# A change to a kernel

A Trainium2 kernel in Tile. Each change is traced through the code before it is run; then its result is given, and at the end why.

## The inputs

From the reference program:

~~~python
D_MODEL = 1024
BATCH = 1
SEQ = 2048
DEPTH = 1
DEC_BATCH = 1
DEC_SEQ = 64
PAST_LEN = 1024
CHUNK = 64
N_META = 16
EPS = 1e-6
F32 = jnp.float32
SSD_HEADS = 8
SSD_HEAD_DIM = 64
SSD_INNER = SSD_HEADS * SSD_HEAD_DIM
SSD_GROUPS = 2
SSD_STATE = 128
SSD_CONV = 4
SSD_CONV_DIM = SSD_INNER + 2 * SSD_GROUPS * SSD_STATE
SSD_IN = SSD_INNER + SSD_CONV_DIM + SSD_HEADS
RW_HEADS = 8
RW_HEAD_DIM = 64
RW_DIM = RW_HEADS * RW_HEAD_DIM
RW_DECAY_LORA = 64
RW_A_LORA = 64
RW_GATE_LORA = 128
RW_IN = 3 * RW_DIM + RW_DECAY_LORA + RW_A_LORA + RW_GATE_LORA
RW_GN_EPS = 64e-5
HG_HEADS = 4
HG_KEY = 128
HG_VAL = 128
HG_KDIM = HG_HEADS * HG_KEY
HG_VDIM = HG_HEADS * HG_VAL
HG_IN = 2 * HG_KDIM + 2 * HG_VDIM
D_MIX = SSD_INNER + RW_DIM + HG_VDIM
N_IN = SSD_IN + RW_IN + HG_IN
D_FF = -(-8 * D_MODEL // (3 * 256)) * 256
EXP_CLAMP = 60.0
kernel_name = 'hymba_ssd_rwkv7_hgrn2_stream_step'
~~~

The reference program's inputs, by name, type and shape:

~~~text
x_prompt: float32 [1, 2048, 1024]
x_sample: float32 [1, 64, 1024]
state_ssm: float32 [1, 1, 8, 64, 128]
state_conv: float32 [1, 1, 3, 1024]
state_rwkv: float32 [1, 1, 8, 64, 64]
state_shift: float32 [1, 1, 1792]
state_hgrn: float32 [1, 1, 4, 128, 128]
meta_tokens: float32 [16, 1024]
norm1_w: float32 [1, 1024]
w_in: float32 [1, 1024, 5384]
conv_w: float32 [1, 4, 1024]
conv_b: float32 [1, 1024]
dt_bias: float32 [1, 8]
a_log: float32 [1, 8]
d_skip: float32 [1, 8]
ssd_norm_w: float32 [1, 512]
rw_mu: float32 [1, 1792]
rw_w0: float32 [1, 512]
rw_w2: float32 [1, 64, 512]
rw_a0: float32 [1, 512]
rw_a2: float32 [1, 64, 512]
rw_g2: float32 [1, 128, 512]
rw_kk: float32 [1, 512]
rw_ka: float32 [1, 512]
rw_rk: float32 [1, 512]
rw_lnx_w: float32 [1, 512]
rw_lnx_b: float32 [1, 512]
hg_lb_logits: float32 [1, 512]
hg_norm_w: float32 [1, 512]
w_out: float32 [1, 1536, 1024]
norm2_w: float32 [1, 1024]
w_gate: float32 [1, 1024, 2816]
w_up: float32 [1, 1024, 2816]
w_down: float32 [1, 2816, 1024]
final_norm_w: float32 [1024]
~~~

## The kernel

This version passes the check below. Parts that the changes do not touch are left out, as marked.

~~~python
import math
from contextlib import ExitStack
import numpy as np
import concourse.bass as bass
import concourse.tile as tile
from concourse import mybir
F32 = mybir.dt.float32
F32R = mybir.dt.float32r
BF16 = mybir.dt.bfloat16
U8 = mybir.dt.uint8
AF = mybir.ActivationFunctionType
ALU = mybir.AluOpType
PSUM = bass.MemoryType.PSUM
DRAM = bass.MemoryType.DRAM
MUL, ADD, SUB, MAX, MIN = ALU.mult, ALU.add, ALU.subtract, ALU.max, ALU.min
P = 128
D = 1024
KD = D // P
DFF = 2816
NFF = DFF // P
NT = 17
LEN = [80] + [128] * 16
CHUNKS = [[0, 1, 2], [3, 4, 5], [6, 7, 8], [9, 10, 11], [12, 13, 14], [15, 16]]
BLOCKS = [[0, 1], [2, 3], [4, 5]]
EARLY = [[0, 1, 2], [3, 4, 5], [6, 7, 8]]
LATE = [[9, 10, 11, 12], [13, 14, 15, 16]]
SUPER = EARLY + LATE
GB, SB_ = 2, 3
RB, WB = 3, 5
HEAD = 4
EPS = 1e-6
CDEC = math.exp(-0.5)
CF = 2
GKS = 1
GLO = 3
URB = 6
RWX, HSX, HSD = 1.08, 1.03, 6.0
COL = 1 / 2360
AHEAD = 4
KOUT = [8, 9, 10, 11, 0, 1, 2, 3, 4, 5, 6, 7]
DB, UB = 1, 5
DSTEP = (-1, 2, 6, 9)
FW = 3
NH = 4
SWITCH = 18
PRE = 3
TAIL = 4
CW = 384
Z0, XBC0, DT0, RW0, HG0 = 0, 512, 1536, 1544, 3336
_CV = {}
_n = 0
for _name, _w in (
    ("convw", 32), ("convb", 8), ("ssdw", 4), ("mu", 14),
    ("kk", 4), ("ka", 4), ("rk", 4), ("lnw", 4), ("lnb", 4), ("lbl", 4), ("hgw", 4),
    ("shift0", 14), ("conv0", 24), ("wa0", 8), ("vmask", 1), ("smask", 1),
):
    _CV[_name] = (_n, _n + _w)
    _n += _w
NCV = _n
NCB = 24
def _bc(ap, dim, n):
    u = ap.unsqueeze(dim)
    shape = list(u.shape)
    shape[dim] = n
    return u.broadcast_to(shape)
def body(tc, A, O, blocks=None, supers=None, dbg=None):
    nc = tc.nc
    V, S, G, T = nc.vector, nc.scalar, nc.gpsimd, nc.tensor
    sbs = BLOCKS if blocks is None else blocks
    supers = SUPER if supers is None else supers
    last_tile = CHUNKS[sbs[-1][-1]][-1]
    es = ExitStack()
    def pool(st, name, bufs=1, **kw):
        return st.enter_context(tc.tile_pool(name=name, bufs=bufs, **kw))
# ... lines 75 to 79 left out
    def mk(p, shape, dt=F32, tag=None, bufs=None):
        uid[0] += 1
        kw = {} if bufs is None else {"bufs": bufs}
        return p.tile(list(shape), dt, tag=tag, name=f"{tag}_{uid[0]}", **kw)
    def const(name, shape, dt=F32, p=None):
        return (p or mc).tile(list(shape), dt, tag=name, name=name)
    def cload(name, shape, src=None, p=None):
        t = const(name, shape, p=p)
        nc.sync.dma_start(t, A[name] if src is None else src)
        return t
    def mm(out, lhsT, rhs, start, stop, more=False):
        return T.matmul(out, lhsT, rhs, start=start, stop=stop, skip_group_check=more)
    def in_turn(ins):
        for a, b in zip(ins, ins[1:]):
            tc.add_manual_dep(b.ins, a.ins.name, mybir.DependencyInfo(
                mybir.DependencyClass.NoSync, mybir.DependencyReason.DATA), reason="in turn")
    flat = lambda ap: ap.rearrange("p a b -> p (a b)")
    by = lambda ap, n: ap.rearrange("p (a b) -> p a b", b=n)
    h64 = lambda ap: by(ap, 64)
    ring = pool(es, "ring")
    gps = pool(es, "gps", space=PSUM)
    mx = pool(stA, "mx", side="right")
    mps = pool(stA, "mps", space=PSUM)
    dtp = pool(stA, "dtp", side="right")
    dst = mk(dtp, [P, CW], tag="dst", bufs=1)
    stG = ExitStack()
    gp = pool(stG, "gp")
    def x_rows(t):
        if t == 0:
            return [(A["x_sample"], 0, 64), (A["meta"], 64, 16)]
        return [(A["x_prompt"][(t - 1) * P:t * P, :], 0, P)]
    def fetch(tiles):
        xs = []
        for t in tiles:
            xt = mk(gp, [P, D], tag="x", bufs=3)
            for src, r0, n in x_rows(t):
                nc.sync.dma_start(xt[r0:r0 + n], src)
            xs.append(xt)
        return xs
    def norm_rows(p, name, tag="nw"):
        w = mk(p, [P, D], tag=tag, bufs=1)
        nc.sync.dma_start(w, A[name].partition_broadcast(P))
        return w
    x0 = fetch(CHUNKS[sbs[0][0]][:1])
    nw1 = norm_rows(gp, "norm1")
    ident = cload("ident", [P, P], p=cst)
    cv = cload("cvec", [P, NCV])
    cb = cload("cbc", [P, NCB], A["cbc"].partition_broadcast(P))
    c = lambda n: cv[:, _CV[n][0]:_CV[n][1]]
    b4 = lambda ap: _bc(ap, 2, P)
    half = const("half", [P, 8], p=cst)
    G.memset(half, -0.5)
    epsk = const("epsk", [P, 1])
    G.memset(epsk, 1e-12)
    rmask = const("rmask", [P, 8, 64], BF16)
    G.memset(rmask, 1.0)
    G.memset(rmask[:, :, 0:1], 0.0)
    Pt = const("Pt", [P, 8, 65])
    G.memset(Pt[:, :, 0:1], 1.0)
    TT = const("TT", [P, 8, 64])
    G.memset(TT, 0.0)
    carry, scarry = const("carry", [P, 14]), const("scarry", [P, 14])
    ccarry, sccarry = const("ccarry", [P, 8, 3]), const("sccarry", [P, 8, 3])
    lb, oml, tmp4, mx4 = (const(n, [P, 4]) for n in ("lb", "oml", "tmp4", "mx4"))
    V.tensor_copy(mx4, c("lbl"))
    V.tensor_tensor(tmp4, c("lbl"), mx4, SUB)
    S.activation(tmp4, tmp4, AF.Exp)
    V.reciprocal(mx4, tmp4)
    V.tensor_tensor(tmp4, tmp4, mx4, MUL)
    V.tensor_tensor(lb, tmp4, tmp4, SUB)
    V.tensor_scalar(oml, lb, -1.0, 1.0, MUL, ADD)
    nea = const("nea", [P, 8])
    S.activation(nea, cb[:, 8:16], AF.Exp)
    V.tensor_scalar(nea, nea, -1.0, None, MUL)
    omu = const("omu", [P, 14])
    V.tensor_scalar(omu, c("mu"), -1.0, 1.0, MUL, ADD)
    cwh = const("cwh", [P, 40])
    V.tensor_scalar(cwh, cv[:, _CV["convw"][0]:_CV["convb"][1]], 0.5, None, MUL)
    kah = const("kah", [P, 4])
    V.tensor_scalar(kah, c("ka"), 0.5, None, MUL)
    wab = const("wab", [P, 8])
    V.tensor_scalar(wab, c("wa0"), 0.5, None, MUL)
    hgwh = const("hgwh", [P, 4])
    V.tensor_scalar(hgwh, c("hgw"), 0.5, None, MUL)
    NG = {"rw": 14, "hg": 20, "ss": 12}
    scr = {(g, ci): dram.tile([P, len(CHUNKS[ci]), n, P], F32, tag=f"{g}{ci}", name=f"{g}{ci}")
           for g, n in NG.items() for ci in range(len(CHUNKS))}
    cscr = [dram.tile([len(ts), 8, P], F32, tag=f"cu{ci}", name=f"cu{ci}") for ci, ts in enumerate(CHUNKS)]
    yscr = [[dram.tile([P, 4, P], F32, tag=f"y{k}_{t}", name=f"y{k}_{t}") for t in range(NT)] for k in range(3)]
    where = {t: (ci, j) for ci, ts in enumerate(CHUNKS) for j, t in enumerate(ts)}
    gbank = lambda: mk(gps, [P, 512], tag="g", bufs=4)
    units = [0]
    split = {}
    def load_unit(src):
        key = str(src)
        wt = mk(ring, [P, 2, 512], F32, tag="w", bufs=WB)
        hi, lo = wt[:, 0].bitcast(F32R), wt[:, 1].bitcast(F32R)
# ... lines 177 to 180 left out
        nc.sync.dma_start(raw, src)
        S.activation(hi, raw, AF.Copy)
        units[0] += 1
        (G if units[0] % 4 < GLO else V).tensor_tensor(lo, raw, wt[:, 0], SUB)
        d = split[key] = dram.tile([P, 2, 512], F32, tag=f"w{units[0]}", name=f"w{units[0]}")
        nc.sync.dma_start(d, wt)
        return hi, lo
    def inv_rms(p, ss, n, w, mult, eps):
        V.tensor_scalar(ss[:n], ss[:n], mult, eps, MUL, ADD)
        rs = mk(p, [P, w], tag=f"rs{w}", bufs=2)
        G.tensor_tensor(rs[:n], ss[:n], half[:n, 0:w], ALU.pow)
        return rs
    def rms_scaled(p, xt, n, wbc, hs, dump=None):
        ss = mk(p, [P, 1], tag="ss", bufs=2)
        if dump is not None:
            S.activation(dump, by(xt[:n], P), AF.Square, accum_out=ss[:n])
        else:
            s2 = mk(p, [P, 2], tag="s2", bufs=2)
            for k4 in range(2):
                S.activation(hs[k4][:n], xt[:n, k4 * 512:k4 * 512 + 512], AF.Square, accum_out=s2[:n, k4:k4 + 1])
            V.tensor_tensor(ss[:n], s2[:n, 0:1], s2[:n, 1:2], ADD)
        rs = inv_rms(p, ss, n, 1, 1.0 / D, EPS)
        for k4 in range(2):
            cs = slice(k4 * 512, k4 * 512 + 512)
            V.scalar_tensor_tensor(hs[k4][:n], xt[:n, cs], rs[:n], wbc[:n, cs], MUL, MUL)
    def transposed(h, k4, n, hi, lo, col, bank):
        pt = by(bank(), P)
        for k in range(4):
            T.transpose(pt[:, k, :n], h[:n, k * P:(k + 1) * P], ident[:n, :n])
        ho, lw = (x[:, 4 * k4:4 * k4 + 4, col:col + n] for x in (hi, lo))
        S.activation(ho, pt[:, :, :n], AF.Copy)
        V.tensor_tensor(lw, pt[:, :, :n], ho.bitcast(F32), SUB)
    def gemm_cm(w, hTs):
        banks = [gbank() for _ in hTs]
        for k0 in range(0, KD, 4):
            hi, lo = load_unit(w[:, k0 * P:(k0 + 4) * P])
            for ps, ((hhi, hlo), n) in zip(banks, hTs):
                for k in range(k0, k0 + 4):
                    wh, wl = (x[:, (k - k0) * P:(k - k0 + 1) * P] for x in (hi, lo))
                    mm(ps[:, :n], wh, hhi[:, k, :n], k == 0, False)
                    mm(ps[:, :n], wh, hlo[:, k, :n], False, False)
                    mm(ps[:, :n], wl, hhi[:, k, :n], False, k == KD - 1)
                yield 12 * n * COL
        return banks
    def gemm_tm(w, hT, tiles):
        banks = [gbank() for _ in tiles]
        for k in range(KD):
            wh, wl = load_unit(w[k * P:(k + 1) * P, :])
            for ps, (o, n) in zip(banks, tiles):
                a, l = (x[:, k, o:o + n] for x in hT)
                mm(ps[:n], a, wh, k == 0, False)
                mm(ps[:n], a, wl, False, False)
                mm(ps[:n], l, wh, False, k == KD - 1)
            yield 3 * len(tiles) * 512 * COL
        return banks
    def gemm_dt(w, hTs):
        banks = [gbank() for _ in hTs]
        raw = mk(ring, [P, 512], tag="raw", bufs=RB)
        nc.sync.dma_start(raw[:, :8 * KD], w)
        wt = by(mk(ring, [P, 2, 512], F32, tag="w", bufs=WB)[:, 0, :16 * KD].bitcast(F32R), 16)
        wr = by(raw[:, :8 * KD], 8)
        S.activation(wt[:, :, 0:8], wr, AF.Copy)
        V.tensor_tensor(wt[:, :, 8:16], wr, wt[:, :, 0:8].bitcast(F32), SUB)
        for ps, ((hhi, hlo), n) in zip(banks, hTs):
            for k in range(KD):
                mm(ps[:16, :n], wt[:, k], hhi[:, k, :n], k == 0, False)
                mm(ps[:16, :n], wt[:, k], hlo[:, k, :n], False, k == KD - 1)
            yield 16 * n * COL
        return banks
    class Chunk:
        def __init__(self, ci):
            self.ci, self.tiles = ci, CHUNKS[ci]
            self.lens = [LEN[t] for t in self.tiles]
            self.N = sum(self.lens)
            self.nt = len(self.tiles)
            self.offs = [sum(self.lens[:i]) for i in range(self.nt)]
            self.first = self.tiles[0] == 0
        def fetch(self):
            self.x = fetch(self.tiles)
        def load(self):
            hi, lo = self.hT = [mk(gp, [P, KD, CW], F32R, tag=tag, bufs=2) for tag in ("hhi", "hlo")]
            hs = [(xt[:, :512], xt[:, 512:]) for xt in self.x]
            for j, n in enumerate(self.lens):
                o = self.offs[j]
                rms_scaled(gp, self.x[j], n, nw1, hs[j], hi[:n, :, o:o + P])
                yield 0.0
                for k4 in range(2):
                    transposed(hs[j][k4], k4, n, hi, lo, o, gbank)
                    yield 0.5
        def store(self, g, ct, st):
            d = scr[g, self.ci]
            if self.first:
                nc.sync.dma_start(d[:, 0, ct, 0:80], st[:, 0:80])
                nc.sync.dma_start(d[:, 1:, ct, :], by(st[:, 80:self.N], P))
            else:
                nc.sync.dma_start(d[:, :, ct, :], by(st[:, :self.N], P))
        def stage(self):
            return mk(gp, [P, CW], tag="stage", bufs=SB_)
        def rw(self, ct, ps):
            N = self.N
            raw = mk(gp, [P, CW + 8], tag="graw", bufs=GB)
            st = self.stage()
            S.activation(st[:, :N], ps[:, :N], AF.Copy, scale=omu[:, ct:ct + 1])
            if self.first:
                G.tensor_copy(raw[:, 0:1], c("shift0")[:, ct:ct + 1])
                G.memset(raw[:, 65:66], 0.0)
                S.activation(raw[:, 1:65], ps[:, 0:64], AF.Copy)
# ... lines 288 to 300 left out
        def hg(self, ct, ps):
            N = self.N
# ... lines 303 to 318 left out
        def rows(self, g, s0, w, fn):
            banks = yield from gemm_tm(w, self.hT, list(zip(self.offs, self.lens)))
            for j, (n, ps) in enumerate(zip(self.lens, banks)):
                for hf in range(2):
                    st = self.stage()[:, :256]
                    if n < P:
                        G.memset(st[64:], 0.0)
                    fn(st[:n], ps[:n, 256 * hf:256 * hf + 256])
                    nc.sync.dma_start(scr[g, self.ci][:, j, s0 + 2 * hf:s0 + 2 * hf + 2, :], by(st, P))
        def v(self):
            return self.rows("hg", 8, A["w_v"], lambda st, ps: S.activation(st, ps, AF.Copy))
        def z(self):
            def gate(st, ps):
                S.activation(st, ps, AF.Tanh, scale=0.5)
                V.scalar_tensor_tensor(st, st, 1.0, ps, ADD, MUL)
            return self.rows("ss", 8, A["w_z"], gate)
        def xb(self, ct, ps):
            N = self.N
            raw = mk(gp, [P, CW + 8], tag="graw", bufs=GB)
            if self.first:
                M = N + 3
                G.tensor_copy(raw[:, 0:3], by(c("conv0"), 3)[:, ct, :])
# ... lines 341 to 344 left out
            else:
                M = N
# ... lines 347 to 364 left out
        def dt(self, ps):
# ... lines 366 to 398 left out
            V.scalar_tensor_tensor(res[:, 0, :nt], pl, 2.0, dx, MUL, ADD)
            if self.first:
                V.tensor_scalar(res[:, 0, 0], res[:, 0, 0], c("vmask"), None, MUL)
            la = res[:, 1]
            V.tensor_tensor(la[:, :nt], res[:, 0, :nt], _bc(nea, 1, nt), MUL)
            j0 = 1 if self.first else 0
            yield
            p1 = gbank()[:, 0:72].rearrange("p (a j h) -> p a j h", a=3, h=8)
            mm(flat(p1[:, 0, j0:nt]), triu, flat(la[:, j0:nt]), True, True)
            mm(flat(p1[:, 1, j0:nt]), ones, flat(la[:, j0:nt]), True, True)
            if self.first:
                mm(p1[:, 0, 0], triu0, la[:, 0], True, True)
                mm(p1[:, 1, 0], blk1, la[:, 0], True, True)
                mm(p1[:, 2, 0], ones[0:64, :], la[0:64, 0], True, True)
            cu = mk(dtp, [P, 3, 8], tag="cu", bufs=4)
            ex = mk(dtp, [P, 3, 3, 8], tag="ex", bufs=4)
            V.tensor_copy(cu[:, :nt], p1[:, 0, :nt])
            V.tensor_copy(ex[:, 0, :nt], p1[:, 0, :nt])
            V.tensor_tensor(ex[:, 1, :nt], p1[:, 1, :nt], cu[:, :nt], SUB)
            V.tensor_copy(ex[:, 2, j0:nt], p1[:, 1, j0:nt])
            if self.first:
                V.tensor_copy(ex[:, 2, 0], p1[:, 2, 0])
            S.activation(ex[:, :, :nt], ex[:, :, :nt], AF.Exp)
            if self.first:
                V.tensor_scalar(ex[:, 0, 0], ex[:, 0, 0], c("smask"), None, MUL)
            yield
            pt = gbank()
            for j in range(nt):
                T.transpose(pt[:8, j * P:(j + 1) * P], cu[:, j], ident)
            S.activation(st[:8, :nt * P], pt[:8, :nt * P], AF.Copy)
            nc.sync.dma_start(cscr[self.ci].rearrange("j h i -> h j i"), by(st[:8, :nt * P], P))
            self.dtres, self.cu, self.ex = res, cu, ex
    chunk = {ci: Chunk(ci) for ci in sum(sbs, [])}
    first = chunk[sbs[0][0]]
    first.x = x0 + fetch(first.tiles[1:])
    def g1(cis, fn, w, cts, after=None):
        for ct in cts:
            banks = yield from gemm_cm(w[ct], [(chunk[ci].hT, chunk[ci].N) for ci in cis])
            for ci, ps in zip(cis, banks):
                getattr(chunk[ci], fn)(ct, ps)
            if after:
                after(ct)
    CB_ = 2
    cbank = lambda: mk(mps, [P, 512], tag="c", bufs=CB_)
    hbank = lambda: mk(mps, [P, 512], tag="h", bufs=1)
    ur = lambda: mk(mx, [P, 512], tag="ur", bufs=URB)
    us = lambda: mk(mx, [P, 512], tag="us", bufs=UB)
    b4k = lambda: mk(mx, [P, 1024], tag="b4k", bufs=3)
    def head_sums(x, y, s):
        V.tensor_tensor(s, x, y, MUL)
        hi, lo = ur().bitcast(F32R), ur().bitcast(F32R)
        S.activation(hi, s, AF.Copy)
        V.tensor_tensor(lo, s, hi.bitcast(F32), SUB)
        yield 2.0
        ps = cbank()
        mm(ps, blk1r, hi, True, False)
        mm(ps, blk1r, lo, False, True)
        return ps
    def rw_mixer(t):
        ci, j = where[t]
        n = LEN[t]
        rin = mk(mx, [P, 14, P], tag="rin", bufs=1)
        if t == 0:
            G.memset(rin[:, :, 80:], 0.0)
# ... lines 463 to 466 left out
        sg = mk(mx, [P, P], tag="sg", bufs=1)
# ... lines 468 to 485 left out
        S.activation(cum, cum, AF.Exp, scale=CDEC)
# ... lines 487 to 492 left out
        S.activation(flat(kp), pss, AF.Ln, bias=epsk)
        S.activation(flat(kp), flat(kp), AF.Exp, scale=-0.5)
# ... lines 495 to 509 left out
        BK = b4k().rearrange("p (a b c) -> p a b c", b=2, c=64)
# ... lines 511 to 513 left out
        L = mk(mx, [P, 2, 8, P], tag="L", bufs=1)
# ... lines 515 to 527 left out
        psc = dram.tile([2, 2, 8, 32, 32], F32, tag="psc", name=f"psc{t}", bufs=2)
# ... lines 529 to 550 left out
        Z = b4k().rearrange("p (c h q) -> p c h q", c=2, q=64)
# ... lines 552 to 565 left out
        psx = dram.tile([32, 32, 32], F32, tag="psx", name=f"psx{t}", bufs=2)
# ... lines 567 to 572 left out
        XA, XT = ur(), ur()
# ... lines 574 to 577 left out
        py = cbank()
# ... lines 579 to 596 left out
        before = []
        for cc in range(2):
# ... lines 599 to 611 left out
            RH = ur()
# ... lines 613 to 643 left out
        streams.append(Stream(rw_tail(t, po, sg, bv), RWX))
    def rw_tail(t, po, sg, bv):
        of = ur()
        os_ = h64(of)
# ... lines 648 to 654 left out
        rs, rs2 = mk(mx, [P, 8], tag="rs8", bufs=1), mk(mx, [P, 8], tag="rs8b", bufs=1)
# ... lines 656 to 674 left out
        ci, j = where[t]
# ... lines 676 to 765 left out
        ss = mk(mx, [P, 4], tag="hss", bufs=1)
# ... lines 767 to 770 left out
        rs = inv_rms(mx, ss, P, 4, 1.0 / P, EPS)
# ... lines 772 to 797 left out
        ci, j = where[t]
# ... lines 799 to 817 left out
        S.activation(dec, dec, AF.Exp, scale=-1.0)
# ... lines 819 to 872 left out
        ss = sm("sss", 2)
        for g in range(2):
            S.activation(yi[:, g * 256:(g + 1) * 256], yb[:, g * 256:(g + 1) * 256], AF.Square, accum_out=ss[:, g:g + 1])
        rs = inv_rms(mx, ss, P, 2, 1.0 / 256, 4 * EPS)
# ... lines 877 to 886 left out
    def hs_mixer(t):
        live = [hg_mixer(t), ss_mixer(t)]
        while live:
            live = [g for g in live if next(g, g) is not g]
            yield HSD
# ... lines 892 to 894 left out
    class Stream:
        def __init__(self, gen, scale):
            self.gen, self.scale, self.t, self.live = gen, scale, now[0], True
        def step(self):
            d = next(self.gen, None)
            if d is None:
                self.live = False
            else:
                self.t = max(self.t, now[0] - 1.0) + d * self.scale
    def mixers(kind, fn):
        for t in range(last_tile + 1):
            while t not in ready[kind]:
                yield 0.5
            yield from fn(t)
    def weave(*gens):
        gens = list(gens)
        while gens:
            for g in list(gens):
                d = next(g, None)
                if d is None:
                    gens.remove(g)
                else:
                    yield d
    def flow(gen):
        for cost in gen:
            now[0] += cost
            for s in list(streams):
                while s.live and s.t <= now[0]:
                    s.step()
            streams[:] = [s for s in streams if s.live]
    def drain(keys):
        while not all(k in done for k in keys):
            for s in list(streams):
                s.step()
            streams[:] = [s for s in streams if s.live]
    ALLY = lambda tiles: [(k, t) for k in range(3) for t in tiles]
    RWA = 64
    flow(first.load())
    triu = cload("triu", [P, P])
    triu0 = cload("triu0", [P, P])
    wa2 = cload("wa2", [P, 512])
    g2 = cload("g2", [P, 512])
    hgm = const("hgm", [P, 6, P], U8)
    raw8 = by(mk(mx, [P, 1024], tag="b4k", bufs=3), P)
    nc.sync.dma_start(raw8[:, 0:6], A["hgmask"])
    nc.sync.dma_start(raw8[:, 6], A["blk1"])
    G.memset(raw8[:, 7], 1.0)
    V.tensor_copy(hgm, raw8[:, 0:6])
    xinit = const("xinit", [P, 8, 32], U8)
    raw_ = mk(mx, [P, 1024], tag="b4k", bufs=3)
    rawx = by(raw_[:, 0:256], 32)
    nc.sync.dma_start(rawx, A["xinit"])
    V.tensor_copy(xinit, rawx)
    rwmask = const("rwmask", [P, P], BF16)
    nc.sync.dma_start(raw_[:, 256:384], A["rwmask"])
    V.tensor_copy(rwmask, raw_[:, 256:384])
    blk1r, onesr = const("blk1r", [P, P], F32R), const("onesr", [P, P], F32R)
    V.tensor_copy(blk1r, raw8[:, 6])
    V.tensor_copy(onesr, raw8[:, 7])
    blk1, ones = blk1r.bitcast(F32), onesr.bitcast(F32)
    Shg, Sss = const("Shg", [P, 4, P]), const("Sss", [P, 512])
    Srw = mk(mx, [P, 4, P], tag="Srw", bufs=3)
    state = [Srw]
    G.memset(Srw, 0.0)
    for e in range(2):
        nc.sync.dma_start(Srw[64 * e:64 * e + 64, :, 64 * e:64 * e + 64], A["rw_s0"][64 * e:64 * e + 64])
    nc.sync.dma_start(Shg, A["hg_s0"])
    nc.sync.dma_start(Sss, A["ss_s0"])
    def projection():
        for si, sb in enumerate(sbs):
            tiles = sum([CHUNKS[ci] for ci in sb], [])
            head = (lambda ci: chunk[ci].v()) if si else (lambda ci: g1([ci], "rw", A["w_rw"], range(HEAD)))
            yield from head(sb[0])
            for ci in sb[1:]:
                if si == 0:
                    chunk[ci].fetch()
                yield from chunk[ci].load()
                yield from head(ci)
            yield from g1(sb, "rw", A["w_rw"], range(0 if si else HEAD, 14))
            ready["rw"] += tiles
            banks = yield from gemm_dt(A["w_dt"], [(chunk[ci].hT, chunk[ci].N) for ci in sb])
            dts = [chunk[ci].dt(ps) for ci, ps in zip(sb, banks)]
            def after(ct):
                if ct in DSTEP:
                    for d in dts:
                        next(d, None)
            after(-1)
            yield from g1(sb, "hg", A["w_hg"], range(12), after)
            yield from g1(sb, "xb", A["w_xb"], range(8))
            nxt = sbs[si + 1] if si + 1 < len(sbs) else []
            if nxt:
                chunk[nxt[0]].fetch()
            if si == 0:
                for ci in sb:
# ... lines 989 to 995 left out
            ready["hs"] += tiles
# ... lines 997 to 1005 left out
    if dbg is not None:
        drain(ALLY(range(last_tile + 1)))
        for k in range(3):
            for ci in sum(sbs, []):
                for t in CHUNKS[ci]:
                    nc.sync.dma_start(dbg["y"][k, t], yscr[k][t])
    def squares(p, xt, n, hf, s2):
        dump = mk(p, [P, 512], tag="w2k", bufs=4)
        S.activation(dump[:n], xt[:, hf * 512:hf * 512 + 512], AF.Square, accum_out=s2[:n, hf:hf + 1])
    def final_norm(p, xt, t, n, fw, queue, s2=None):
        ss = mk(p, [P, 1], tag="ss", bufs=2)
        if s2 is None:
            s2 = mk(p, [P, 2], tag="s2", bufs=2)
            squares(p, xt, n, 0, s2)
        squares(p, xt, n, 1, s2)
        V.tensor_tensor(ss[:n], s2[:n, 0:1], s2[:n, 1:2], ADD)
        rs = inv_rms(p, ss, n, 1, 1.0 / D, EPS)
        for hf in range(2):
            cs = slice(hf * 512, hf * 512 + 512)
            V.scalar_tensor_tensor(xt[:, cs], xt[:, cs], rs[:n], fw[:n, cs], MUL, MUL)
            queue.dma_start(O["y_prompt"][(t - 1) * P:t * P, cs] if t else O["y_sample"][:, cs], xt[:, cs])
    class Ffn:
        def __init__(self, fp, tiles):
            self.fp, self.tiles, self.W = fp, tiles, FW * P
            self.due = None
            self.nt = len(tiles)
            self.lens = [P if t else 64 for t in tiles]
            self.N = sum(self.lens)
            self.offs = [sum(self.lens[:i]) for i in range(self.nt)]
        def w2k(self):
            return mk(self.fp, [P, 512], tag="w2k", bufs=4)
        def hl(self, p, tag, n, bufs=1):
            return [mk(p, [P, n, self.W], F32R, tag=tag + x, bufs=bufs) for x in ("hi", "lo")]
        def rows(self, m, hl, k0, yr=None):
            for i, t in enumerate(self.tiles):
                yr = yr or mk(self.fp, [P, 4, P], tag="yr", bufs=2)
                nc.sync.dma_start(yr, yscr[m][t])
                hi, lo = (x[:, k0:k0 + 4, i * P:i * P + P] for x in hl)
                S.activation(hi, yr, AF.Copy)
                V.tensor_tensor(lo, yr, hi.bitcast(F32), SUB)
                yr = None
        def start(self):
            yr = mk(self.fp, [P, 4, P], tag="yr", bufs=2)
            self.y3 = self.hl(self.fp, "y3", 4)
            self.rows(2, self.y3, 0, yr)
# ... lines 1051 to 1060 left out
            def scaled(i):
                hs[i] = self.w2k(), self.w2k()
                rms_scaled(fp, acc[:, i, :], self.lens[i], nw, hs[i])
            def add(i):
                n = self.lens[i]
                V.tensor_tensor(acc[:n, i, cs], banks[i][:n], acc[:n, i, cs], ADD)
            def mms(i, k, wh, wl):
                yh, yl = (ya[0][:, k], ya[1][:, k]) if k < 8 else (y3[0][:, k - 8], y3[1][:, k - 8])
                ti = slice(i * P, i * P + P)
                mm(banks[i], yh[:, ti], wh, k == KOUT[0], False)
                mm(banks[i], yh[:, ti], wl, False, False)
                mm(banks[i], yl[:, ti], wh, False, k == KOUT[-1])
# ... lines 1073 to 1098 left out
        def ffn(self, fa, fb):
            NS = slice(0, self.N)
# ... lines 1101 to 1115 left out
        def rest(self):
            f0, mhi, mlo = self.due
            fw = norm_rows(self.fp, "fw")
            wds = [self.down_units(f0, hf) for hf in range(2)]
            for i in range(self.nt):
                for hf in range(2):
                    self.down_tile(i, hf, mhi, mlo, wds[hf])
                    yield 3 * CF * 512 * COL
                self.final(i, fw)
        def down(self, f0, mhi, mlo):
            for hf in range(2):
                wds = self.down_units(f0, hf)
                for i in range(self.nt):
                    self.down_tile(i, hf, mhi, mlo, wds)
                    yield 3 * CF * 512 * COL
        def down_units(self, f0, hf):
            return [load_unit(A["w_down"][f * P:(f + 1) * P, hf * 512:hf * 512 + 512]) for f in range(f0, f0 + CF)]
        def down_tile(self, i, hf, mhi, mlo, wds):
            o, n, cs = self.offs[i], self.lens[i], slice(hf * 512, hf * 512 + 512)
            ps = gbank()
            for f, (hi, lo) in enumerate(wds):
                a, l = mhi[:, f, o:o + P], mlo[:, f, o:o + P]
                mm(ps, a, hi, f == 0, False)
                mm(ps, a, lo, False, False)
                mm(ps, l, hi, False, f == CF - 1)
            V.tensor_tensor(self.acc[:n, i, cs], ps[:n], self.acc[:n, i, cs], ADD)
        def final(self, i, fw):
            t, n = self.tiles[i], self.lens[i]
            final_norm(self.fp, self.acc[:n, i, :], t, n, fw, G)
    if supers:
# ... lines 1146 to 1165 left out
        def t_sums(key, q, queue):
            def ld(n):
                r = mk(ring, [P, 512], tag="raw", bufs=RB)
                queue.dma_start(r, q[n])
                return r
            def st(n, r):
                d = tdram[key, n] = dram.tile([P, 512], F32, tag=f"{key}{n}", name=f"{key}{n}")
                G.dma_start(d, r)
# ... lines 1174 to 1184 left out
        def quarters(key, kk):
            if key in ("w_gate", "w_up"):
                return [A[key][2 * kk + f][:, h * 512:h * 512 + 512] for h in range(2) for f in range(2)]
            if key == "wo":
                k = kk // 2 * 4 + kk % 2
                return [A["w_out"][d, k + 2 * h] for h in range(2) for d in range(2)]
            return [A["w_down"][(2 * kk + h) * P:(2 * kk + h + 1) * P, d * 512:d * 512 + 512] for h in range(2) for d in range(2)]
        def prep_sums():
            for key, kks in (("wo", (4, 5, 0, 1, 2, 3)), ("w_gate", range(PRE)), ("w_up", range(PRE))):
                for kk in kks:
                    t_sums(f"{key}{kk}", quarters(key, kk), nc.sync)
                    yield 35.0
        def parts(raw):
            wt = mk(ring, [P, 2, 512], F32, tag="w", bufs=WB)
            hi, lo = wt[:, 0].bitcast(F32R), wt[:, 1].bitcast(F32R)
            S.activation(hi, raw, AF.Copy)
            V.tensor_tensor(lo, raw, wt[:, 0], SUB)
            return hi, lo
        def b_part(key, kk, n):
            if n[0] == "b":
                return load_unit(quarters(key, kk)[("b11", "b12", "b21", "b22").index(n)])
            raw = mk(ring, [P, 512], tag="raw", bufs=RB)
            nc.sync.dma_start(raw, tdram[f"{key}{kk}", n])
            return parts(raw)
        PRODS = [("a11", "b11", 0, True, (0, 0)), ("s3", "t3", 1, True, (1, 1)), ("s2", "t2", 0, False, (1, 0)),
# ... lines 1210 to 1219 left out
                def mms(j, kk, op, wu):
                    (ah, al), (wh, wl) = op, wu
                    js = slice(j * P, j * P + P)
                    mm(ps[j], ah[:, js], wh, fresh and kk == order[0], False, not fresh)
                    mm(ps[j], ah[:, js], wl, False, False, not fresh)
                    mm(ps[j], al[:, js], wh, False, kk == order[-1], not fresh)
# ... lines 1226 to 1247 left out
        def op_tile(tag="op"):
            if tag == "op":
                opn[0] += 1
                p, tag, bufs = (lq, "op", 3) if opn[0] % 4 else (lqx, "opx", 1)
            else:
                p, bufs = lqa, 3
            o = mk(p, [P, 2, 4, 512], F32, tag=tag, bufs=bufs)
            return o[:, 0].bitcast(F32R), o[:, 1].bitcast(F32R)
        def to_parts(hi, lo, src):
            S.activation(hi, src, AF.Copy)
            V.tensor_tensor(lo, src, hi.bitcast(F32), SUB)
        tile_of = lambda h, j: LATE[h][j]
        xs2 = [[dram.tile([P, D], F32, tag=f"xs{h}{j}", name=f"xs{h}{j}") for j in range(NH)] for h in range(2)]
# ... lines 1261 to 1279 left out
        lo_ = pool(stO, "lo", reuse_waits="tile")
# ... lines 1281 to 1288 left out
        hs = {}
# ... lines 1290 to 1308 left out
        def scaled(h, j):
            hs[h, j] = [mk(lo_, [P, 512], tag="w2k", bufs=4) for _ in range(2)]
            rms_scaled(lo_, acc[h][j], P, nw, hs[h, j])
            G.dma_start(xs2[h][j], acc[h][j])
        def turned(h, j, k4):
            pt = by(ybank(), P)
            for k in range(4):
                T.transpose(pt[:, k, :], hs[h, j][k4][:, k * P:(k + 1) * P], ident)
            return pt
        hop = {}
        def second_rows(a):
            if a == "s1":
                for j in range(2):
                    scaled(1, j)
# ... lines 1323 to 1358 left out
        msc = {(n, g): dram.tile([P, 4, 512], F32, tag=f"m{n}{g}", name=f"m{n}{g}") for n, *_ in PRODS for g in range(3)}
        def columns(key, i):
            q = dict(zip(("b11", "b12", "b21", "b22"), quarters(key, i)))
            raw = {}
            if i >= PRE:
# ... lines 1364 to 1371 left out
                raw = {"t3": b22, "t1": b12, "t2": b11, "t4": b21}
            def prod(ps, a, b, first=True):
                hi, lo = parts(raw[b]) if b in raw else b_part(key, i, b)
                ah, al = hop[a]
                for k in range(4):
                    wh, wl = (x[:, k * P:(k + 1) * P] for x in (hi, lo))
                    mm(ps, wh, ah[:, k], first and k == 0, False, not first)
                    mm(ps, wh, al[:, k], False, False, not first)
                    mm(ps, wl, ah[:, k], False, k == 3, not first)
            def copy(tag, ps, bufs):
                r = mk(lc if tag[1] == "2" else lp, [P, 512], tag=tag, bufs=bufs)
                with tc.high_priority() if i < PRE else ExitStack():
                    S.activation(r, ps, AF.Copy)
                return r
            add = lambda r, ps: V.tensor_tensor(r, ps, r, ADD)
            pre = i < PRE
            def second(first):
                nonlocal x, c21, c22
                if first:
                    y = xbank() if pre else ybank()
                    prod(y, "a22", "t4")
                    c21 = copy("c21", y, 6)
                else:
                    x = xbank()
                    prod(x, "s1", "t1")
                    c22 = copy("c22", x, 4)
# ... lines 1398 to 1423 left out
            def __init__(self, i):
                self.i, self.gens, self.out = i, [columns("w_gate", i), columns("w_up", i)], [None, None]
            def step(self):
                for n, g in enumerate(self.gens):
                    try:
                        next(g)
                    except StopIteration as e:
                        self.out[n] = e.value
# ... lines 1432 to 1464 left out
        def m_group(name, kks):
            n = len(kks)
            hi, lo = op_tile()
            for a in range(0, n, 2):
                w = min(2, n - a)
                raw = mk(lm, [P, 2, 512], tag="mraw", bufs=3)
                nc.sync.dma_start(raw[:, :w], msc[name, kks[0] // 4][:, a:a + w])
                to_parts(hi[:, a:a + w], lo[:, a:a + w], raw[:, :w])
            return [(hi[:, i], lo[:, i]) for i in range(n)]
        ahead_ = m_group("a11", range(4))
        sq = [mk(l2, [P, 2], tag="sq", bufs=NH) for _ in range(NH)]
        def rows_done(a):
            for j in range(NH):
                if a == "s1":
                    final_norm(l2, acc[1][j], tile_of(1, j), P, fw, G)
                elif a == "a12":
                    squares(l2, acc[0][j], P, 0, sq[j])
# ... lines 1482 to 1492 left out
        stA.close()
    es.close()
def _chan(a):
    a = a.reshape(-1, a.shape[-1] // P, P)
    return a.transpose(2, 0, 1).reshape(P, -1)
def _cm_units(w, cols):
    w = w[:, cols[0]:cols[1]]
    n = w.shape[1] // P
    return np.ascontiguousarray(w.reshape(KD, P, n, P).transpose(2, 1, 0, 3).reshape(n, P, KD * P))
def _tm_units(w, ku, kt=KD):
    n = w.shape[1]
    return np.ascontiguousarray(w.reshape(kt // ku, ku, P, n).transpose(0, 2, 1, 3).reshape(kt // ku, P, ku * n))
def prep(inp):
    g = {k: np.asarray(v) for k, v in inp.items()}
    f4 = np.float32
    A = {}
    w = g["w_in"][0]
    A["x_prompt"] = g["x_prompt"][0]
    A["x_sample"] = g["x_sample"][0]
    A["meta"] = g["meta_tokens"]
    A["w_rw"] = _cm_units(w, (RW0, RW0 + 1792))
    A["w_hg"] = np.concatenate([_cm_units(w, (HG0, HG0 + 1024)), _cm_units(w, (HG0 + 1536, HG0 + 2048))])
    A["w_v"] = w[:, HG0 + 1024:HG0 + 1536]
    A["w_xb"] = _cm_units(w, (XBC0, XBC0 + 1024))
    A["w_z"] = w[:, Z0:Z0 + 512]
    A["w_dt"] = w[:, DT0:DT0 + 8].reshape(KD, P, 8).transpose(1, 0, 2).reshape(P, KD * 8)
    wo = g["w_out"][0]
    A["w_out"] = np.stack([wo[:, 512 * i:512 * i + 512].reshape(12, P, 512) for i in range(2)])
    A["w_gate"] = _cm_units(g["w_gate"][0], (0, DFF))
    A["w_up"] = _cm_units(g["w_up"][0], (0, DFF))
    A["w_down"] = g["w_down"][0]
    A["fw"] = g["final_norm_w"].reshape(1, D)
    A["norm1"], A["norm2"] = g["norm1_w"].reshape(1, D), g["norm2_w"].reshape(1, D)
    rowi = np.arange(P)
    vec = {
        "convw": g["conv_w"][0], "convb": g["conv_b"],
        "ssdw": g["ssd_norm_w"], "mu": g["rw_mu"], "kk": g["rw_kk"], "ka": g["rw_ka"], "rk": g["rw_rk"],
        "lnw": g["rw_lnx_w"], "lnb": g["rw_lnx_b"], "lbl": g["hg_lb_logits"], "hgw": g["hg_norm_w"],
        "shift0": g["state_shift"][0],
    }
    cols = [_chan(vec[n]) if n in vec else None for n in _CV]
    names = list(_CV)
    cols[names.index("conv0")] = g["state_conv"][0, 0].reshape(3, 8, P).transpose(2, 1, 0).reshape(P, 24)
    cols[names.index("wa0")] = np.concatenate([_chan(g["rw_w0"]), _chan(g["rw_a0"])], axis=1)
    cols[names.index("vmask")] = (rowi < 80).astype(f4).reshape(P, 1)
    cols[names.index("smask")] = (rowi < 64).astype(f4).reshape(P, 1)
    A["cvec"] = np.concatenate(cols, axis=1)
    A["cbc"] = np.concatenate([g["dt_bias"][0], g["a_log"][0], g["d_skip"][0]]).reshape(1, NCB)
    A["wa2"] = np.concatenate([g["rw_w2"][0], g["rw_a2"][0]], axis=0)
    A["g2"] = g["rw_g2"][0]
    A["rw_s0"] = g["state_rwkv"][0, 0].reshape(4, 2, 64, 64).transpose(1, 3, 0, 2).reshape(P, 4, 64)
    A["hg_s0"] = g["state_hgrn"][0, 0].transpose(1, 0, 2)
    A["ss_s0"] = g["state_ssm"][0, 0].transpose(2, 0, 1).reshape(P, 512)
    A["ident"] = np.eye(P, dtype=f4)
    s, t = rowi[:, None], rowi[None, :]
    A["rwmask"] = np.where(t >= 64, (t % 64) > (s % 64), (t % 64) >= (s % 64)).astype(f4)
    A["triu"] = (t >= s).astype(f4)
    A["triu0"] = ((t >= s) & (t // 64 == s // 64)).astype(f4)
    A["blk1"] = (t // 64 == s // 64).astype(f4)
    A["xinit"] = (4 * np.arange(8)[None, :, None] + (rowi // 32)[:, None, None] == np.arange(32)[None, None, :]).astype(f4)
    hm = [((s // (2 * b) == t // (2 * b)) & (s // b % 2 == 0) & (t // b % 2 == 1)) for b in (1, 2, 4, 8, 16, 32, 64)]
    hm = [hm[0], hm[1] & (s % 2 == 0), hm[1] & (s % 2 == 1), hm[2], hm[3] | hm[4] | hm[5] | hm[6], hm[3] | hm[4] | hm[5]]
    A["hgmask"] = np.stack(hm, axis=1).astype(f4)
    return {k: np.ascontiguousarray(v) for k, v in A.items()}
OUTS = {
    "y_prompt": (2048, D), "y_sample": (64, D),
# ... lines 1559 to 1561 left out
def post(r):
    def states(p):
        ssm = r[p + "_ssm"].reshape(P, 8, 64).transpose(1, 2, 0)
        conv = r[p + "_conv"].transpose(2, 1, 0).reshape(3, 1024)
        rw = r[p + "_rwkv"].reshape(2, 64, 4, 64).transpose(2, 0, 3, 1).reshape(8, 64, 64)
        sh = r[p + "_shift"].transpose(1, 0).reshape(1792)
        return tuple(np.ascontiguousarray(a)[None, None] for a in (ssm, conv, rw, sh, r[p + "_hgrn"]))
    return (r["y_prompt"][None], r["y_sample"][None]) + states("p") + states("s")
def kernel(**inputs):
    import concourse.bacc as _bacc
    from concourse.bass_utils import run_bass_kernel_spmd as _run
    arrays = prep(inputs)
    nc = _bacc.Bacc("TRN2", target_bir_lowering=False, num_devices=1)
    A = {n: nc.dram_tensor("in_" + n, a.shape, mybir.dt.from_np(a.dtype), kind="ExternalInput").ap()
         for n, a in arrays.items()}
    O = {n: nc.dram_tensor("out_" + n, s, F32, kind="ExternalOutput").ap() for n, s in OUTS.items()}
    with tile.TileContext(nc, schedule_with_timeline_sim=True) as tc:
        body(tc, A, O)
    r = _run(nc, [{"in_" + n: a for n, a in arrays.items()}], core_ids=[0])
    return post({n: r.results[0]["out_" + n] for n in OUTS})
~~~

## The check

Each version is built for the chip and then run in the instruction-level simulator with its race detector on. The run must end, and the outputs must be finite and agree with the reference within bounds. A version can fail by a data race, a semaphore race, a deadlock, NaN or inf, wrong values, a read of memory that it has not written, or a refusal by the build. The simulator fills memory that was never written with NaN and refuses most reads of bytes that still belong to an earlier tile. Tile gives a tile its slot at its first write; tiles of one tag take their slots in the order in which the code first writes them, while other ready work may be reordered; a deadlock over slots is found when the kernel is built.

## Change 1, to the kernel above

~~~diff
--- before.py
+++ after.py
@@ -52,7 +52,7 @@
 for _name, _w in (
     ("convw", 32), ("convb", 8), ("ssdw", 4), ("mu", 14),
     ("kk", 4), ("ka", 4), ("rk", 4), ("lnw", 4), ("lnb", 4), ("lbl", 4), ("hgw", 4),
-    ("shift0", 14), ("conv0", 24), ("wa0", 8), ("vmask", 1), ("smask", 1),
+    ("shift0", 14), ("conv0", 24), ("wa0", 8), ("vmask", 1), ("smask", 1), ("norm1", 8),
 ):
     _CV[_name] = (_n, _n + _w)
     _n += _w
@@ -108,20 +108,30 @@
         if t == 0:
             return [(A["x_sample"], 0, 64), (A["meta"], 64, 16)]
         return [(A["x_prompt"][(t - 1) * P:t * P, :], 0, P)]
-    def fetch(tiles):
-        xs = []
-        for t in tiles:
-            xt = mk(gp, [P, D], tag="x", bufs=3)
+    def squares_of(tiles, buf):
+        ss = mk(gp, [P, 4], tag="xss", bufs=2)
+        if tiles[0] == 0:
+            G.memset(ss, 1.0)
+        for j, t in enumerate(tiles):
+            xt = buf()
             for src, r0, n in x_rows(t):
                 nc.sync.dma_start(xt[r0:r0 + n], src)
-            xs.append(xt)
-        return xs
+            xt = xt[:LEN[t]]
+            S.activation(xt, xt, AF.Square, accum_out=ss[:LEN[t], j:j + 1])
+        return ss
+    def turned_rows(ci):
+        xT = mk(gp, [P, KD, CW], tag="xT", bufs=1)
+        n = sum(LEN[t] for t in CHUNKS[ci])
+        for k in range(0, KD, 4):
+            nc.sync.dma_start(xT[:, k:k + 4, :n], A[f"xt{ci}"][:, k:k + 4])
+        return xT
     def norm_rows(p, name, tag="nw"):
         w = mk(p, [P, D], tag=tag, bufs=1)
         nc.sync.dma_start(w, A[name].partition_broadcast(P))
         return w
-    x0 = fetch(CHUNKS[sbs[0][0]][:1])
-    nw1 = norm_rows(gp, "norm1")
+    c0 = sbs[0][0]
+    ss0 = squares_of(CHUNKS[c0], lambda: mk(mx, [P, 1024], tag="b4k", bufs=3))
+    xT0 = turned_rows(c0)
     ident = cload("ident", [P, P], p=cst)
     cv = cload("cvec", [P, NCV])
     cb = cload("cbc", [P, NCB], A["cbc"].partition_broadcast(P))
@@ -190,15 +200,12 @@
         rs = mk(p, [P, w], tag=f"rs{w}", bufs=2)
         G.tensor_tensor(rs[:n], ss[:n], half[:n, 0:w], ALU.pow)
         return rs
-    def rms_scaled(p, xt, n, wbc, hs, dump=None):
+    def rms_scaled(p, xt, n, wbc, hs):
         ss = mk(p, [P, 1], tag="ss", bufs=2)
-        if dump is not None:
-            S.activation(dump, by(xt[:n], P), AF.Square, accum_out=ss[:n])
-        else:
-            s2 = mk(p, [P, 2], tag="s2", bufs=2)
-            for k4 in range(2):
-                S.activation(hs[k4][:n], xt[:n, k4 * 512:k4 * 512 + 512], AF.Square, accum_out=s2[:n, k4:k4 + 1])
-            V.tensor_tensor(ss[:n], s2[:n, 0:1], s2[:n, 1:2], ADD)
+        s2 = mk(p, [P, 2], tag="s2", bufs=2)
+        for k4 in range(2):
+            S.activation(hs[k4][:n], xt[:n, k4 * 512:k4 * 512 + 512], AF.Square, accum_out=s2[:n, k4:k4 + 1])
+        V.tensor_tensor(ss[:n], s2[:n, 0:1], s2[:n, 1:2], ADD)
         rs = inv_rms(p, ss, n, 1, 1.0 / D, EPS)
         for k4 in range(2):
             cs = slice(k4 * 512, k4 * 512 + 512)
@@ -256,17 +263,30 @@
             self.offs = [sum(self.lens[:i]) for i in range(self.nt)]
             self.first = self.tiles[0] == 0
         def fetch(self):
-            self.x = fetch(self.tiles)
+            self.ss = squares_of(self.tiles, lambda: mk(gp, [P, D], tag="xq", bufs=1))
+            self.xT = turned_rows(self.ci)
         def load(self):
             hi, lo = self.hT = [mk(gp, [P, KD, CW], F32R, tag=tag, bufs=2) for tag in ("hhi", "hlo")]
-            hs = [(xt[:, :512], xt[:, 512:]) for xt in self.x]
+            N, xT, ss = self.N, self.xT, self.ss
+            nt = self.nt
+            V.tensor_scalar(ss[:, :nt], ss[:, :nt], 1.0 / D, EPS, MUL, ADD)
+            rs = mk(gp, [P, 4], tag="xrs", bufs=2)
+            G.tensor_tensor(rs[:, :nt], ss[:, :nt], half[:, 0:nt], ALU.pow)
+            dg, rb = by(self.stage(), P), self.stage()
             for j, n in enumerate(self.lens):
-                o = self.offs[j]
-                rms_scaled(gp, self.x[j], n, nw1, hs[j], hi[:n, :, o:o + P])
-                yield 0.0
-                for k4 in range(2):
-                    transposed(hs[j][k4], k4, n, hi, lo, o, gbank)
-                    yield 0.5
+                V.tensor_scalar(dg[:n, j, :n], ident[:n, :n], rs[:n, j:j + 1], None, MUL)
+            yield 1.0
+            ps = gbank()
+            for j, n in enumerate(self.lens):
+                mm(ps[:, self.offs[j]:self.offs[j] + n], ones[:n], dg[:n, j, :n], True, True)
+            S.activation(rb[:, :N], ps[:, :N], AF.Copy)
+            yield 1.0
+            for k in range(0, KD, 2):
+                for i in (k, k + 1):
+                    V.scalar_tensor_tensor(xT[:, i, :N], xT[:, i, :N], c("norm1")[:, i:i + 1], rb[:, :N], MUL, MUL)
+                S.activation(hi[:, k:k + 2, :N], xT[:, k:k + 2, :N], AF.Copy)
+                V.tensor_tensor(lo[:, k:k + 2, :N], xT[:, k:k + 2, :N], hi[:, k:k + 2, :N].bitcast(F32), SUB)
+                yield 1.0
         def store(self, g, ct, st):
             d = scr[g, self.ci]
             if self.first:
@@ -430,7 +450,7 @@
             self.dtres, self.cu, self.ex = res, cu, ex
     chunk = {ci: Chunk(ci) for ci in sum(sbs, [])}
     first = chunk[sbs[0][0]]
-    first.x = x0 + fetch(first.tiles[1:])
+    first.ss, first.xT = ss0, xT0
     def g1(cis, fn, w, cts, after=None):
         for ct in cts:
             banks = yield from gemm_cm(w[ct], [(chunk[ci].hT, chunk[ci].N) for ci in cis])
@@ -929,6 +949,11 @@
             streams[:] = [s for s in streams if s.live]
     ALLY = lambda tiles: [(k, t) for k in range(3) for t in tiles]
     RWA = 64
+    onesr = const("onesr", [P, P], F32R)
+    one_ = mk(mx, [P, P], tag="sg", bufs=1)
+    G.memset(one_, 1.0)
+    V.tensor_copy(onesr, one_)
+    ones = onesr.bitcast(F32)
     flow(first.load())
     triu = cload("triu", [P, P])
     triu0 = cload("triu0", [P, P])
@@ -938,7 +963,6 @@
     raw8 = by(mk(mx, [P, 1024], tag="b4k", bufs=3), P)
     nc.sync.dma_start(raw8[:, 0:6], A["hgmask"])
     nc.sync.dma_start(raw8[:, 6], A["blk1"])
-    G.memset(raw8[:, 7], 1.0)
     V.tensor_copy(hgm, raw8[:, 0:6])
     xinit = const("xinit", [P, 8, 32], U8)
     raw_ = mk(mx, [P, 1024], tag="b4k", bufs=3)
@@ -948,10 +972,9 @@
     rwmask = const("rwmask", [P, P], BF16)
     nc.sync.dma_start(raw_[:, 256:384], A["rwmask"])
     V.tensor_copy(rwmask, raw_[:, 256:384])
-    blk1r, onesr = const("blk1r", [P, P], F32R), const("onesr", [P, P], F32R)
+    blk1r = const("blk1r", [P, P], F32R)
     V.tensor_copy(blk1r, raw8[:, 6])
-    V.tensor_copy(onesr, raw8[:, 7])
-    blk1, ones = blk1r.bitcast(F32), onesr.bitcast(F32)
+    blk1 = blk1r.bitcast(F32)
     Shg, Sss = const("Shg", [P, 4, P]), const("Sss", [P, 512])
     Srw = mk(mx, [P, 4, P], tag="Srw", bufs=3)
     state = [Srw]
@@ -1502,11 +1525,18 @@
 def _tm_units(w, ku, kt=KD):
     n = w.shape[1]
     return np.ascontiguousarray(w.reshape(kt // ku, ku, P, n).transpose(0, 2, 1, 3).reshape(kt // ku, P, ku * n))
+def _turned(g, ci):
+    x = np.concatenate([g["x_sample"][0], g["meta_tokens"], g["x_prompt"][0]], axis=0)
+    at = np.cumsum([0] + LEN)
+    x = x[at[CHUNKS[ci][0]]:at[CHUNKS[ci][-1] + 1]]
+    return x.T.reshape(KD, P, -1).transpose(1, 0, 2)
 def prep(inp):
     g = {k: np.asarray(v) for k, v in inp.items()}
     f4 = np.float32
     A = {}
     w = g["w_in"][0]
+    for ci in range(len(CHUNKS)):
+        A[f"xt{ci}"] = _turned(g, ci)
     A["x_prompt"] = g["x_prompt"][0]
     A["x_sample"] = g["x_sample"][0]
     A["meta"] = g["meta_tokens"]
@@ -1522,13 +1552,13 @@
     A["w_up"] = _cm_units(g["w_up"][0], (0, DFF))
     A["w_down"] = g["w_down"][0]
     A["fw"] = g["final_norm_w"].reshape(1, D)
-    A["norm1"], A["norm2"] = g["norm1_w"].reshape(1, D), g["norm2_w"].reshape(1, D)
+    A["norm2"] = g["norm2_w"].reshape(1, D)
     rowi = np.arange(P)
     vec = {
         "convw": g["conv_w"][0], "convb": g["conv_b"],
         "ssdw": g["ssd_norm_w"], "mu": g["rw_mu"], "kk": g["rw_kk"], "ka": g["rw_ka"], "rk": g["rw_rk"],
         "lnw": g["rw_lnx_w"], "lnb": g["rw_lnx_b"], "lbl": g["hg_lb_logits"], "hgw": g["hg_norm_w"],
-        "shift0": g["state_shift"][0],
+        "shift0": g["state_shift"][0], "norm1": g["norm1_w"],
     }
     cols = [_chan(vec[n]) if n in vec else None for n in _CV]
     names = list(_CV)
~~~

### Trace

1. The diff, hunk by hunk.
 - `_CV` gains `("norm1", 8)`, so NCV goes from 134 to 142.
 - `fetch` becomes `squares_of` (tag `xss`, [P,4], 2 slots) and `turned_rows` (tag `xT`, [P,8,384], 1 slot, from new inputs `xt{ci}`).
 - The first chunk's squares use `b4k` tiles of `mx`. `nw1` is gone.
 - `rms_scaled` loses `dump`.
 - `Chunk.fetch` uses `xq` (1 slot). `load` uses `xrs`, two `stage` tiles, one `g` bank and `ones`.
 - `first.ss, first.xT` replace `first.x`.
 - `onesr`/`ones` are built before `flow(first.load())`, through a tile of tag `sg`. The `raw8[:, 7]` memset goes.
 - `prep` adds `_turned` and the `norm1` columns and drops A["norm1"].

2. Host layout. The concatenation has 64 + 16 + 2048 = 2128 rows, and LEN sums to 80 + 16·128 = 2128. `at` has 18 entries, so chunk 5 takes at[15]..at[17], 256 rows. Chunk 0 gives 336 and chunk 1 gives 384. `x.T.reshape(KD, P, -1).transpose(1, 0, 2)` puts channel 128k+p at [p, k, row]. `_chan` of 1024 values gives [p, k] = channel 128k+p. Both index the same channel, and the dict order of `_CV` drives both the offsets and `cols`, so `c("norm1")[:, i:i+1]` is the right column.

3. Is every byte of `ss` written before `V.tensor_scalar(ss[:, :nt], ...)`? For chunk 0, `G.memset(ss, 1.0)` fills all 128 rows, then the Square writes `ss[:80, 0:1]`, `ss[:128, 1:2]` and `ss[:128, 2:3]`. Rows 80..127 of column 0 keep 1.0. For chunk 3 every LEN is 128, so columns 0..2 are full. Chunk 5 has nt = 2 and reads two columns. The accumulator overwrites, as the `accum_out` tiles in `rms_scaled` (never zeroed) show. `pow` reads `half[:, 0:nt]`, filled by `G.memset(half, -0.5)` before load is traced.

4. Square in place: `xt` is cut to `[:LEN[t]]`, so tile 0 reads rows 0..79, written by the DMAs at 0:64 and 64:80. Input and output are the same pattern on ScalarE, as in `S.activation(cum, cum, ...)`. Nobody reads the squared rows, because the projection now takes `xT`.

5. The broadcast. `dg[:n, j, :n]` = ident·rs; for j=0 it is [80,80], for the others [128,128]. Are unwritten parts of `dg` read? The matmul takes `dg[:n, j, :n]` only, exactly what was written. `ones[:n]` is [80,128], contraction 80, output [128,80] at column 0; then 128 columns at 80 and 128 at 208, ending at 336. All fit one 2 KiB bank (384 at most). Out[m,i] = Σ 1·dg[k,i] = rs[i], since the off-diagonals are 0·finite.

6. Three start=True matmuls go into one bank. The Trainium skill's PSUM page states that a first matmul clears written-bits for the whole bank on its quadrants, which hurts only a group still accumulating. Each of these is closed by its own stop and occupies disjoint columns; the data stays. `p1` in `dt` has the same form. Operands are both F32: `dg` is an F32 tile and `ones` is a bitcast view.

7. Who writes `ones` before load reads it? `G.memset(one_, 1.0)`, `V.tensor_copy(onesr, one_)` and the assignment of `ones` all precede `flow(first.load())`; a generator body looks the name up only when run. `dt` sees the same name. `raw8[:, 7]` has no other printed reader. The value 1.0 survives F32R. `one_` ([P,P], `sg`, same shape as the mixer's) dies after the copy, so the one slot frees.

8. The `b4k` slots: tiles 0, 1 and 2 take the three slots; `raw8` is the fourth. Its first write needs the first Square finished, which depends on the input DMAs and on `G.memset(ss, 1.0)`. No cycle.

9. `xT` with one slot, 12,288 bytes: chunk 1's fetch is traced after chunk 0's load, so the slot waits on earlier readers only. For later blocks `chunk[nxt[0]].fetch()` is printed; the load of nxt[0] and the fetch of nxt[1] sit among left-out lines of `projection`. Could nxt[1] be fetched before nxt[0] is loaded? In the passing version `x` had 3 slots and chunks 2 and 4 fill all three. A further `x` tile written before those were read would have deadlocked. The hidden order is therefore load, then fetch, which one `xT` slot also serves. `xss` has two slots. `xq` has one: each DMA waits for the preceding Square, which never waits on a later tile.

10. `stage` with 3 slots now also serves load. `dg` is written before the first yield and last read by the matmuls; `rb` is first written by `S.activation(rb[:, :N], ps[:, :N], AF.Copy)` after them. In code order at most one of the two is needed at any time, even though both `tile()` calls come together, since slots come at first write. If the hidden code weaves load with `z()`, `rows` opens and closes each stage between yields, leaving a live count of 2. The `g` bank of load is taken and drained between two yields: 3 held by rows plus 1 is 4.

11. The final loop. For k = 0, 2, 4, 6 it scales planes k and k+1 in place with a [P,1] scalar and `rb`, then writes `hi` and `lo` over :N. After k=6 all 8 planes are written, and `gemm_cm`, `gemm_dt` and `gemm_tm` read columns below N only. Two SBUF inputs of each VectorE instruction start at partition 0, so the quadrant rule of the Trainium skill's VectorE page is met. The product x·w·rs is merely reordered from x·rs·w, a rounding difference; the hi/lo split is unchanged.

12. Space. In `gp`, 3·4096 + 4096 = 16,384 bytes leave, and 12,288 + 4096 = 16,384 enter. The small tiles `ss`/`rs1` trade against `xss`/`xrs`, at tens of bytes; `cvec` grows by 32 bytes. The total cannot be formed from the printed lines, and growth is tiny.

13. Remaining users of removed things: `rms_scaled(fp, ...)` and `rms_scaled(lo_, ...)` pass no dump. `final_norm` and the later norms have their own weights. No printed line reads `self.x`, `nw1` or A["norm1"] any more. Left-out lines cannot be checked.

14. Weighing: no printed line gives a fault. The riskiest new access is the single-slot `xT` rewritten by the next fetch; it closes because `yield from chunk[ci].load()` precedes any further fetch, as the old three-slot `x` already demanded. The remaining doubt is the few extra bytes and the hidden lines of `projection`. The forecast is that the version passes.

Verdict before the run: it passes the check (chance of passing: 88 in 100).

### Result

The version passed the check. It also gave the right result on a Trainium2 chip.

## Why change 1 passed

A near version read memory that it had not written, or went out of bounds:

~~~text
RuntimeError: Attempt to read data for sbuf tensor xss_45_490 (id: 78) accessed memory that's partially uninitialized
~~~

From that version to this one:

~~~diff
--- before.py
+++ after.py
@@ -201,13 +201,10 @@
         G.tensor_tensor(rs[:n], ss[:n], half[:n, 0:w], ALU.pow)
         return rs
-    def rms_scaled(p, xt, n, wbc, hs, dump=None):
+    def rms_scaled(p, xt, n, wbc, hs):
         ss = mk(p, [P, 1], tag="ss", bufs=2)
-        if dump is not None:
-            S.activation(dump, by(xt[:n], P), AF.Square, accum_out=ss[:n])
-        else:
-            s2 = mk(p, [P, 2], tag="s2", bufs=2)
-            for k4 in range(2):
-                S.activation(hs[k4][:n], xt[:n, k4 * 512:k4 * 512 + 512], AF.Square, accum_out=s2[:n, k4:k4 + 1])
-            V.tensor_tensor(ss[:n], s2[:n, 0:1], s2[:n, 1:2], ADD)
+        s2 = mk(p, [P, 2], tag="s2", bufs=2)
+        for k4 in range(2):
+            S.activation(hs[k4][:n], xt[:n, k4 * 512:k4 * 512 + 512], AF.Square, accum_out=s2[:n, k4:k4 + 1])
+        V.tensor_tensor(ss[:n], s2[:n, 0:1], s2[:n, 1:2], ADD)
         rs = inv_rms(p, ss, n, 1, 1.0 / D, EPS)
         for k4 in range(2):
@@ -272,7 +269,8 @@
             hi, lo = self.hT = [mk(gp, [P, KD, CW], F32R, tag=tag, bufs=2) for tag in ("hhi", "hlo")]
             N, xT, ss = self.N, self.xT, self.ss
-            V.tensor_scalar(ss, ss, 1.0 / D, EPS, MUL, ADD)
+            nt = self.nt
+            V.tensor_scalar(ss[:, :nt], ss[:, :nt], 1.0 / D, EPS, MUL, ADD)
             rs = mk(gp, [P, 4], tag="xrs", bufs=2)
-            G.tensor_tensor(rs, ss, half[:, 0:4], ALU.pow)
+            G.tensor_tensor(rs[:, :nt], ss[:, :nt], half[:, 0:nt], ALU.pow)
             dg, rb = by(self.stage(), P), self.stage()
             for j, n in enumerate(self.lens):
~~~

The place that could most easily have broken is the partly written tile `xss`. `squares_of` takes `ss` as [P, 4] but writes one column per tile of the chunk: three columns, or two for chunk 5. Only chunk 0 gets `G.memset(ss, 1.0)`, which also covers rows 80..127 of its column 0. In `load`, `V.tensor_scalar(ss[:, :nt], ss[:, :nt], 1.0 / D, EPS, MUL, ADD)` and the `pow` on `ss[:, :nt]` therefore read only written bytes.

The near version read all of `ss` and `half[:, 0:4]`. Column 3 is unwritten in every chunk but chunk 0, and column 2 also in chunk 5. The message, `sbuf tensor xss_45_490` "partially uninitialized", names that tag. The reader is likely the `V.tensor_scalar(ss, ss, ...)` of chunk 1, the first load without the memset; the message does not name the instruction. Of the lines that differ, only those with `nt` bear on it; the `rms_scaled` hunk just drops a branch.

The deciding rule, that most reads of never-written memory are refused, this one among them, comes from the check's text and the message. On a chip the stray columns would feed nothing, since `rs[:n, j:j + 1]` uses j below nt; not run.

The trace in hindsight. Step 3 decided it: it matches the written columns 0..2, and nt = 2 for chunk 5, to the read `ss[:, :nt]`, and covers rows 80..127 of chunk 0. It does not say that column 3 is unwritten outside chunk 0, and step 14 ranks the `xT` slot as the riskiest access instead.

Step 9 rests partly on left-out lines of `projection`: "would have deadlocked" is inferred, since other ready work may be reordered. Step 14 repeats it in "precedes any further fetch"; the printed lines show this for chunks 0, 1 and 3, and leave it open for chunks 2 and 4. Step 10's weaving with `z()` is also conditional on unseen lines. The pass settles that the build found room and no slot cycle, the doubts left by steps 9, 10 and 12.

To carry over. When a change gives a fixed-width statistics tile one written column per item, compare the columns written with those each whole-tile operation reads, for every group size and for groups that skip the memset.
